# A change to a kernel

A Trainium2 kernel in Tile. Each change is traced through the code before it is run; then its result is given, and at the end why.

## The inputs

From the reference program:

~~~python
D_MODEL = 1024
BATCH = 1
SEQ = 2048
DEPTH = 1
DEC_BATCH = 8
DEC_SEQ = 8
PAST_LEN = 16384
PAGE_SIZE = 128
MIX_WIDTH = D_MODEL
SGU_WIDTH = MIX_WIDTH // 2
SGU_GROUPS = 8
SGU_GROUP_DIM = SGU_WIDTH // SGU_GROUPS
SGU_CHUNK = 128
RET_WIDTH = MIX_WIDTH - SGU_WIDTH
RET_HEADS = 4
RET_DK = RET_WIDTH // RET_HEADS
RET_DV = RET_WIDTH // RET_HEADS
RET_CHUNK = 128
ROPE_THETA = 10000.0
PLE_DIM = 256
RMS_EPS = 1e-6
LN_EPS = 1e-5
IN_WIDTH = 3 * SGU_WIDTH + RET_HEADS * (2 * RET_DK + 2 * RET_DV)
kernel_name = "hybrid_sgu_retention_decode_step"
_drawn_inputs = setup_inputs
def setup_inputs(seed: int = 0) -> dict:
    key = jax.random.key(seed)
    ks = jax.random.split(key, 16)
    f32 = jnp.float32
    nrm = lambda k, shape, s: jax.random.normal(k, shape, f32) * s
    return {
        "x_prompt": nrm(ks[0], (BATCH, SEQ, D_MODEL), 1.0),
        "x_sample": nrm(ks[1], (DEC_BATCH, DEC_SEQ, D_MODEL), 1.0),
        "state_ret": nrm(ks[2], (DEPTH, DEC_BATCH, RET_HEADS, RET_DK, RET_DV), 0.5),
        "p_prompt": nrm(ks[3], (DEPTH, BATCH, SEQ, PLE_DIM), 1.0),
        "p_sample": nrm(ks[4], (DEPTH, DEC_BATCH, DEC_SEQ, PLE_DIM), 1.0),
        "w_in": nrm(ks[5], (DEPTH, D_MODEL, IN_WIDTH), D_MODEL ** -0.5),
        "w_out": nrm(ks[6], (DEPTH, MIX_WIDTH, D_MODEL), MIX_WIDTH ** -0.5),
        "norm_pre": 1.0 + nrm(ks[7], (DEPTH, D_MODEL), 0.05),
        "norm_post": 1.0 + nrm(ks[8], (DEPTH, D_MODEL), 0.05),
        "sgu_w": nrm(ks[9], (DEPTH, SGU_GROUPS, SGU_CHUNK, SGU_CHUNK), SGU_CHUNK ** -0.5),
        "sgu_b": 1.0 + nrm(ks[10], (DEPTH, SGU_GROUPS, SGU_CHUNK), 0.1),
        "sgu_ln": 1.0 + nrm(ks[11], (DEPTH, SGU_WIDTH), 0.05),
        "ret_gn": 1.0 + nrm(ks[12], (DEPTH, RET_HEADS * RET_DV), 0.05),
        "w_ple_proj": nrm(ks[13], (DEPTH, PLE_DIM, D_MODEL), PLE_DIM ** -0.5),
        "w_ple_gate": nrm(ks[14], (DEPTH, D_MODEL, D_MODEL), D_MODEL ** -0.5),
    }
def setup_inputs(seed=0):
    import zlib
    import numpy as np
    out = dict(_drawn_inputs(seed))
    spreads = {}
    factors = {}
    for name, (base, spread) in spreads.items():
        noise = np.random.default_rng([zlib.crc32(name.encode()), seed]).standard_normal(out[name].shape)
        drawn = base * np.exp(spread * noise) if base else spread * noise
        out[name] = __import__('jax').numpy.asarray(drawn.astype(out[name].dtype))
    for name, factor in factors.items():
        out[name] = (out[name] * factor).astype(out[name].dtype)
    return out
~~~

## The kernel

This version passes the check below.

~~~python
import heapq
import math
from contextlib import ExitStack
import numpy as np
import concourse.bacc as bacc
import concourse.bass as bass
import concourse.tile as tile
from concourse import bass_utils, mybir
from concourse._compat import with_exitstack
F32 = mybir.dt.float32
F32R = mybir.dt.float32r
BF16 = mybir.dt.bfloat16
AF = mybir.ActivationFunctionType
ALU = mybir.AluOpType
ENG = mybir.EngineType
P = 128
D = 1024
KD = 8
NT = 16
TS = 64
SB = 8
SL = 8
PAST = 16384
HEADS = 4
DK = 128
G = 8
RMS_EPS = 1e-6
LN_EPS = 1e-5
GELU_C = math.sqrt(2.0 / math.pi)
GELU_A = 0.044715
SAMPLE = NT
GAMMA = [1.0 - 2.0 ** (-5.0 - h) for h in range(HEADS)]
PH_T = 102
PH_S = 112
PH_U = 74
PH_O = 136
LAG_L = 14
LAG_O = 30
LAG_D = 12
LAG_W = 14
WARM = 36
class Stream:
    def __init__(self):
        self.count = 0
        self.live = []
        self.seq = 0
        self.events = []
    def at(self, count, fn):
        self.seq += 1
        heapq.heappush(self.events, (count, self.seq, fn))
    def later(self, lag, fn):
        self.at(self.count + lag, fn)
    def start(self, gen, lag=0):
        self.seq += 1
        item = [self.count + lag, self.seq, gen]
        self.live.append(item)
        return item
    def _step(self, item):
        try:
            lag = next(item[2])
            item[0] = self.count + (lag or 0)
        except StopIteration:
            self.live.remove(item)
    def _due(self):
        while self.events and self.events[0][0] <= self.count:
            heapq.heappop(self.events)[2]()
    def tick(self):
        self.count += 1
        self._due()
        for item in sorted((i for i in self.live if i[0] <= self.count), key=lambda i: (i[0], i[1])):
            self.pe = False
            self._step(item)
            if self.pe:
                break
    def finish(self, item):
        while item in self.live:
            self._step(item)
    def drain(self):
        while self.live or self.events:
            self.tick()
@with_exitstack
def hybrid_step(ctx: ExitStack, tc: tile.TileContext, a: dict):
    nc = tc.nc
    V, S, GP, PE, SY = nc.vector, nc.scalar, nc.gpsimd, nc.tensor, nc.sync
    const = ctx.enter_context(tc.tile_pool(name="const", bufs=1))
    ring = ctx.enter_context(tc.tile_pool(name="ring", bufs=52))
    big = ctx.enter_context(tc.tile_pool(name="big", bufs=10))
    work = ctx.enter_context(tc.tile_pool(name="work", bufs=2))
    ps_main = ctx.enter_context(tc.tile_pool(name="ps_main", bufs=4, space=bass.MemoryType.PSUM))
    ps_side = ctx.enter_context(tc.tile_pool(name="ps_side", bufs=4, space=bass.MemoryType.PSUM))
    dram = ctx.enter_context(tc.tile_pool(name="dram", bufs=1, space=bass.MemoryType.DRAM))
    uid = [0]
    def name(s):
        uid[0] += 1
        return f"{s}_{uid[0]}"
    def wtile(shape, dt=F32):
        return ring.tile(shape, dt, tag="W", name=name("W"))
    def vtile(shape, dt=F32):
        return work.tile(shape, dt, tag="v2", name=name("v2"), bufs=8)
    def xtile(shape, dt=F32):
        return big.tile(shape, dt, tag="X", name=name("X"))
    def t2k(shape, dt=F32):
        return work.tile(shape, dt, tag="t2", name=name("t2"), bufs=10)
    def t1k(shape, dt=F32):
        return work.tile(shape, dt, tag="t1", name=name("t1"), bufs=11)
    def c4k(shape, dt=F32):
        return work.tile(shape, dt, tag="c4", name=name("c4"), bufs=2)
    def tiny(w):
        return work.tile([P, w], F32, tag="tiny", name=name("ti"), bufs=16)
    def zbank():
        return ps_main.tile([P, 512], F32, tag="z", name=name("z"))
    def sbank():
        return ps_side.tile([P, 512], F32, tag="s", name=name("s"))
    f = lambda ap: ap.bitcast(F32)
    specs = dict(npre=[P, KD], mask=[P, HEADS, P], tril=[P, P], cols=[P, 16], sbias=[P, G], sbias_s=[TS, G], mask_s=[TS, TS], maskb=[P, SB])
    cst = {k: const.tile(s, F32, name="c_" + k) for k, s in specs.items()}
    npre, mask, tril, cols, sbias, sbias_s, mask_s, maskb = (cst[k] for k in specs)
    SY.dma_start(out=npre, in_=a["npre"])
    wk = {False: cols[:, 0:4], True: cols[0:TS, 4:8]}
    epsd = {False: cols[:, 8:12], True: cols[0:TS, 12:16]}
    rsall = const.tile([P, NT + 1, 4], F32, name="rsall")
    nhalf = const.tile([P, 2], F32, name="nhalf")
    GP.memset(nhalf, -0.5)
    zero = const.tile([P, P], BF16, name="zero")
    GP.memset(zero, 0.0)
    warm = const.tile([P, 1], F32, name="warm")
    S.activation(out=warm, in_=nhalf[:, 0:1], func=AF.Tanh)
    mixT = [dram.tile([4 if t < NT else 2, P, KD, 32], F32, name=f"mixT{t}") for t in range(NT + 1)]
    x2T = [dram.tile([4 if t < NT else 2, P, KD, 32], F32, name=f"x2T{t}") for t in range(NT + 1)]
    x2d = [dram.tile([P if t < NT else TS, D], F32, name=f"x2d{t}") for t in range(NT + 1)]
    st = Stream()
    np_ = lambda t: TS if t == SAMPLE else P
    def store(dst, src, q=None):
        st.later(LAG_D, lambda: (q or SY).dma_start(out=dst, in_=src))
    def blocks(tile_, src, n):
        nk = src.shape[1] // P
        out = tile_.rearrange("p (b k r) -> p b k r", b=4, r=32)
        V.transpose(out=out.rearrange("p b k r -> p k b r"), in_=src.rearrange("p (k b r) -> p k b r", b=4, r=32))
        return out
    def scatter(dst, src, n, qu=None):
        def go(q):
            (qu or SY).dma_start(
                out=dst[q].rearrange("(b c) k r -> c b k r", b=4), in_=src[32 * q : 32 * q + 32]
            )
        for q in range(n // 32):
            st.later(LAG_D + 3 * q, lambda q=q: go(q))
    def mm(out, l, r, start, stop):
        st.pe = True
        PE.matmul(out, lhsT=l, rhs=r, start=start, stop=stop)
    def weight_pass(specs):
        table, steps = {}, []
        for spec in specs:
            cell = []
            def load(spec=spec, cell=cell):
                raw = wtile([P, 512])
                SY.dma_start(out=raw, in_=spec[2])
                cell.append(raw)
            def high(spec=spec, cell=cell):
                raw, sc = cell[0], spec[3]
                hi = wtile([P, 512], F32R)
                if sc is None:
                    S.copy(out=hi, in_=raw)
                else:
                    S.activation(out=hi, in_=raw, func=AF.Copy, scale=sc)
                cell.append(hi)
            def low(spec=spec, cell=cell):
                (raw, hi), sc = cell, spec[3]
                lo = wtile([P, 512], F32R)
                if sc is None:
                    V.tensor_tensor(out=lo, in0=raw, in1=f(hi), op=ALU.subtract)
                else:
                    V.scalar_tensor_tensor(out=lo, in0=raw, scalar=sc, in1=f(hi), op0=ALU.mult, op1=ALU.subtract)
                table[spec[0], spec[1]] = (hi, lo)
                cell.clear()
            steps.append((load, high, low))
        return table, steps
    def fill(steps, counts):
        for (load, high, low), c in zip(steps, counts):
            st.at(c - LAG_W, load)
            st.at(c, high)
            st.at(c + 3, low)
    def in_specs(groups):
        return [(g, k, a["w_in"][g, k], npre[:, k : k + 1]) for g in groups for k in range(KD)]
    def split_cols(raw, t, eng):
        if t == SAMPLE:
            cat = xtile([P, KD, P], F32R)
            hi, lo, ops = cat[:, :, 0:TS], cat[:, :, TS:P], (cat,)
        else:
            hi, lo = ops = xtile([P, KD, P], F32R), xtile([P, KD, P], F32R)
        if len(raw.shape) == 4:
            hi, lo = (o.rearrange("p k (a r) -> p a k r", r=32) for o in (hi, lo))
        S.copy(out=hi, in_=raw)
        yield 5
        eng.tensor_tensor(out=lo, in0=raw, in1=f(hi), op=ALU.subtract)
        return ops
    def load_xT(t):
        raw = xtile([P, KD, TS if t == SAMPLE else P])
        SY.dma_start(out=raw, in_=(a["xsT"] if t == SAMPLE else a["xT"][t]))
        return raw
    def load_tok(t):
        raw = xtile([P, D])
        SY.dma_start(out=raw[0 : np_(t)], in_=(a["xs"] if t == SAMPLE else a["x"][t]))
        return raw
    def main_mms(t, ops, table, g, ks, bank):
        out = []
        n = len(ks)
        for i, k in enumerate(ks):
            first, last = i == 0, i == n - 1
            if t == SAMPLE:
                out.append(lambda k=k, first=first: mm(bank[0], ops[0][0][:, k, :], table[g, k][0], first, False))
                out.append(lambda k=k, last=last: mm(bank[0], ops[0][0][:, k, :], table[g, k][1], False, last))
            else:
                out.append(lambda k=k, first=first: mm(bank[0], ops[0][0][:, k, :], table[g, k][0], first, False))
                out.append(lambda k=k: mm(bank[0], ops[0][0][:, k, :], table[g, k][1], False, False))
                out.append(lambda k=k, last=last: mm(bank[0], ops[0][1][:, k, :], table[g, k][0], False, last))
        return out
    def result_of(t, bank):
        yield 1
        if t != SAMPLE:
            return bank
        c = t2k([TS, 512])
        S.copy(out=c, in_=bank[TS:P, :])
        yield 3
        V.tensor_tensor(out=c, in0=bank[0:TS, :], in1=c, op=ALU.add)
        yield 3
        return c
    def rms_scale(out, ssq, n, scale):
        GP.tensor_scalar(out=out, in0=ssq, scalar1=scale, scalar2=RMS_EPS, op0=ALU.mult, op1=ALU.add)
        GP.tensor_tensor(out=out, in0=out, in1=nhalf[0:n, 0:1], op=ALU.pow)
    sgu = {}
    def sgu_weights():
        raw = xtile([P, G, P])
        SY.dma_start(out=raw, in_=a["sguT"])
        yield 20
        V.tensor_tensor(out=raw, in0=raw, in1=tril.unsqueeze(1).broadcast_to([P, G, P]), op=ALU.mult)
        hi, lo = c4k([P, G, P], F32R), c4k([P, G, P], F32R)
        yield 6
        S.copy(out=hi, in_=raw)
        yield 5
        V.tensor_tensor(out=lo, in0=raw, in1=f(hi), op=ALU.subtract)
        sgu["w"] = (hi, lo)
    def sgu_norm():
        lnw = work.tile([P, 512], F32, tag="lc", name="lnw", bufs=1)
        SY.dma_start(out=lnw, in_=a["sgu_ln"])
        sgu["ln"] = lnw
    def sgu_weights_sample():
        raw = t2k([TS, G, TS])
        SY.dma_start(out=raw, in_=a["sguT_s"])
        yield 16
        V.tensor_tensor(out=raw, in0=raw, in1=mask_s.unsqueeze(1).broadcast_to([TS, G, TS]), op=ALU.mult)
        sgu["ws"] = raw
    def gelu(src, t):
        n = np_(t)
        rs = rsall[0:n, t, 0:1]
        g = t2k([P, 512])[0:n]
        S.activation(out=g, in_=src, func=AF.Square, scale=rs)
        yield 4
        V.tensor_scalar(out=g, in0=g, scalar1=GELU_A, scalar2=1.0, op0=ALU.mult, op1=ALU.add)
        V.scalar_tensor_tensor(out=g, in0=src, scalar=rs, in1=g, op0=ALU.mult, op1=ALU.mult)
        yield 5
        S.activation(out=g, in_=g, func=AF.Tanh, scale=GELU_C)
        yield 4
        V.scalar_tensor_tensor(out=g, in0=g, scalar=1.0, in1=src, op0=ALU.add, op1=ALU.mult)
        return g
    sbatch = {}
    su_ = {}
    def s_post(t, part, bank):
        n = np_(t)
        src = yield from result_of(t, bank)
        rsh, s2 = rsall[0:n, t, 1:2], rsall[0:n, t, 2:3]
        b = t // 4
        if part == 0:
            w = yield from gelu(src, t)
            stt = tiny(6)[0:n]
            V.bn_stats(out=stt, in_=w)
            mv = tiny(2)[0:n]
            V.bn_aggr(out=mv, in_=stt)
            yield 5
            fc = tiny(1)[0:n]
            GP.tensor_tensor(out=fc, in0=mv[:, 1:2], in1=rsall[0:n, t, 3:4], op=ALU.add)
            GP.tensor_tensor(out=fc, in0=fc, in1=nhalf[0:n, 0:1], op=ALU.pow)
            yield 6
            V.tensor_scalar(out=w, in0=w, scalar1=mv[:, 0:1], scalar2=fc, op0=ALU.subtract, op1=ALU.mult)
            yield 2
            GP.tensor_tensor(out=w, in0=w, in1=sgu["ln"][0:n], op=ALU.mult)
            yield 7
            if t == SAMPLE:
                store(a["o_sguv"], w)
                sbatch["v", b] = w
            else:
                if t % 4 == 0:
                    sbatch["v", b] = tuple(
                        [[vtile([P, 2, 4, 64], F32R) for _ in range(4)] for _ in range(2)]
                    )
                his, los = sbatch["v", b]
                for q in range(4):
                    o = his[q][:, :, t % 4, :]
                    i = w.rearrange("p (g c) -> p g c", g=G)[:, 2 * q : 2 * q + 2, :]
                    S.copy(out=o, in_=i)
                    yield 1
                    GP.tensor_tensor(out=los[q][:, :, t % 4, :], in0=i, in1=f(o), op=ALU.subtract)
        elif part == 1:
            su_[t] = yield from gelu(src, t)
        else:
            th = t2k([P, 512])[0:n]
            S.activation(out=th, in_=src, func=AF.Tanh, scale=rsh)
            yield 4
            V.scalar_tensor_tensor(out=th, in0=th, scalar=1.0, in1=src, op0=ALU.add, op1=ALU.mult)
            if t == SAMPLE:
                uu = t2k([TS, 512])
            else:
                if t % 2 == 0:
                    sbatch["u", t // 2] = xtile([P, 2, 512])
                uu = sbatch["u", t // 2][:, t % 2, :]
            while t not in su_:
                yield 1
            V.scalar_tensor_tensor(out=uu, in0=su_.pop(t), scalar=s2, in1=th, op0=ALU.mult, op1=ALU.mult)
            if t == SAMPLE:
                st.start(sgu_sample(uu), 40)
            elif t % 4 == 3:
                st.start(sgu_batch(b), 40)
    def sgu_batch(b):
        whi, wlo = sgu["w"]
        vh, vl = sbatch.pop(("v", b))
        us = [sbatch.pop(("u", 2 * b + j)) for j in range(2)]
        for q in range(4):
            ps = sbank().rearrange("p (g t c) -> p g t c", g=2, t=4)
            for j in range(2):
                g = 2 * q + j
                mm(ps[:, j], whi[:, g, :], vh[q][:, j], True, False)
                yield 0
                mm(ps[:, j], whi[:, g, :], vl[q][:, j], False, False)
                yield 0
                mm(ps[:, j], wlo[:, g, :], vh[q][:, j], False, True)
                yield 0
            yield 1
            for j in range(2):
                g = 2 * q + j
                for h in range(2):
                    u = us[h][:, :, 64 * g : 64 * g + 64]
                    V.scalar_tensor_tensor(
                        out=u, in0=ps[:, j, 2 * h : 2 * h + 2, :], scalar=sbias[:, g : g + 1], in1=u,
                        op0=ALU.add, op1=ALU.mult,
                    )
        for h in range(2):
            yield 2
            for i in range(2):
                bt = blocks(t2k([P, 512]), us[h][:, i, :], P)
                scatter(mixT[4 * b + 2 * h + i][:, :, 0:4, :], bt, P)
                yield 2
    def sgu_sample(uu):
        v = sbatch.pop(("v", SAMPLE // 4))
        ps = sbank()
        for g in range(G):
            c = slice(64 * g, 64 * g + 64)
            mm(ps[0:TS, c], sgu["ws"][:, g, :], v[:, c], True, True)
            yield 0
        yield 1
        for g in range(G):
            c = slice(64 * g, 64 * g + 64)
            V.scalar_tensor_tensor(
                out=uu[:, c], in0=ps[0:TS, c], scalar=sbias_s[:, g : g + 1], in1=uu[:, c], op0=ALU.add, op1=ALU.mult
            )
        scatter(mixT[SAMPLE][:, :, 0:4, :], blocks(t2k([TS, 512]), uu, TS), TS)
    def rms_of_x(t, tok):
        n = np_(t)
        junk = xtile([P, D])[0:n]
        acc = tiny(1)[0:n]
        S.activation(out=junk, in_=tok[0:n], func=AF.Square, accum_out=acc)
        yield 6
        r = rsall[0:n, t, 0:1]
        GP.tensor_scalar(out=acc, in0=acc, scalar1=1.0 / D, scalar2=RMS_EPS, op0=ALU.mult, op1=ALU.add)
        GP.tensor_tensor(out=r, in0=acc, in1=nhalf[0:n, 0:1], op=ALU.pow)
        GP.tensor_scalar(out=rsall[0:n, t, 3:4], in0=acc, scalar1=4.0 * LN_EPS, scalar2=None, op0=ALU.mult)
        GP.tensor_scalar(out=rsall[0:n, t, 1:2], in0=r, scalar1=0.5, scalar2=None, op0=ALU.mult)
        GP.tensor_tensor(out=rsall[0:n, t, 2:3], in0=rsall[0:n, t, 1:2], in1=rsall[0:n, t, 1:2], op=ALU.mult)
    ret = {}
    def r_qk(t, pr, bank):
        base = st.count - 24
        n = np_(t)
        smp = t == SAMPLE
        src = (yield from result_of(t, bank))[0:n]
        rs = rsall[0:n, t, 0:1]
        cs = ret.pop(("cs", t))
        v8 = src.rearrange("p (x c) -> p x c", c=64)
        t1, t2 = t2k([P, 4, 2, 64])[0:n], t2k([P, 4, 2, 64])[0:n]
        cosb = cs[0:n, 0:64].unsqueeze(1).broadcast_to([n, 8, 64])
        sinb = cs[0:n, 64:128].unsqueeze(1).broadcast_to([n, 8, 64])
        V.scalar_tensor_tensor(out=t1.rearrange("p x y c -> p (x y) c"), in0=v8, scalar=rs, in1=cosb, op0=ALU.mult, op1=ALU.mult)
        V.scalar_tensor_tensor(out=t2.rearrange("p x y c -> p (x y) c"), in0=v8, scalar=rs, in1=sinb, op0=ALU.mult, op1=ALU.mult)
        yield 6
        qk = t2k([P, 4, 2, 64])[0:n]
        GP.tensor_tensor(out=qk[:, :, 0, :], in0=t1[:, :, 0, :], in1=t2[:, :, 1, :], op=ALU.subtract)
        GP.tensor_tensor(out=qk[:, :, 1, :], in0=t1[:, :, 1, :], in1=t2[:, :, 0, :], op=ALU.add)
        qk = qk.rearrange("p x y c -> p x (y c)")
        w = wk[smp][:, 2 * pr : 2 * pr + 2].unsqueeze(2).broadcast_to([n, 2, P])
        GP.tensor_tensor(out=qk[:, 2:4, :], in0=qk[:, 2:4, :], in1=w, op=ALU.mult)
        ret["k", t] = qk
        yield 10
        bt = blocks(t2k([P, 512])[0:n], qk.rearrange("p x c -> p (x c)"), n)
        qkT = dram.tile([n // 32, P, 4, 32], F32, tag=f"qkT{n}", name=name("qkT"), bufs=4)
        scatter(qkT, bt, n)
        yield max(0, base + PH_T - LAG_L - st.count)
        raw = t2k([P, n // 32, 4, 32])
        SY.dma_start(out=raw, in_=qkT.rearrange("a p k r -> p a k r"))
        yield LAG_L
        T = t2k([P, 4, n])
        S.copy(out=T.rearrange("p k (a r) -> p a k r", r=32), in_=raw)
        ret["T", t] = (T, st.count + 3)
    def r_vg(t, pr, bank):
        n = np_(t)
        base = st.count - 48
        src = (yield from result_of(t, bank))[0:n]
        rs, rsh = rsall[0:n, t, 0:1], rsall[0:n, t, 1:2]
        v = t1k([P, 2, P])[0:n]
        S.activation(out=v.rearrange("p h e -> p (h e)"), in_=src[:, 0:256], func=AF.Copy, scale=rs)
        g = t1k([P, 256])[0:n]
        S.activation(out=g, in_=src[:, 256:512], func=AF.Tanh, scale=rsh)
        yield 4
        V.scalar_tensor_tensor(out=g, in0=g, scalar=1.0, in1=src[:, 256:512], op0=ALU.add, op1=ALU.mult)
        yield 2
        GP.tensor_tensor(out=g, in0=g, in1=ret["gn"][0:n, 256 * pr : 256 * pr + 256], op=ALU.mult)
        yield max(0, base + PH_U - st.count)
        yield from (r_sample if t == SAMPLE else r_tile)(t, pr, v, g)
    def r_scores(t, msk):
        n = np_(t)
        while ("T", t) not in ret or st.count < ret["T", t][1]:
            yield 2
        T = ret["T", t][0]
        ps = sbank()[0:n, 0 : 2 * n].rearrange("p (h c) -> p h c", h=2)
        for h in range(2):
            mm(ps[:, h, :], T[:, 2 + h, :], T[:, h, :], True, True)
            yield 0
        yield 1
        s = t1k([P, 2, n])[0:n]
        V.tensor_tensor(out=s, in0=ps, in1=msk, op=ALU.mult)
        ret["S", t] = s
    def r_norm(t, pr, ps, g):
        n = np_(t)
        smp = t == SAMPLE
        yield 1
        stt = tiny(12).rearrange("p (h s) -> p h s", h=2)[0:n]
        mv = tiny(4).rearrange("p (h s) -> p h s", h=2)[0:n]
        for h in range(2):
            V.bn_stats(out=stt[:, h, :], in_=ps[:, h, :])
        for h in range(2):
            V.bn_aggr(out=mv[:, h, :], in_=stt[:, h, :])
        yield 3
        hs = slice(2 * pr, 2 * pr + 2)
        fc = tiny(2)[0:n]
        GP.tensor_tensor(out=fc, in0=mv[:, :, 1], in1=epsd[smp][:, hs], op=ALU.add)
        GP.tensor_tensor(out=fc, in0=fc, in1=nhalf[0:n], op=ALU.pow)
        GP.tensor_scalar(out=fc, in0=fc, scalar1=rsall[0:n, t, 1:2], scalar2=None, op0=ALU.mult)
        yield 6
        o = t1k([P, 2, P])[0:n]
        for h in range(2):
            V.tensor_scalar(
                out=o[:, h, :], in0=ps[:, h, :], scalar1=mv[:, h, 0:1], scalar2=fc[:, h : h + 1],
                op0=ALU.subtract, op1=ALU.mult,
            )
        yield 3
        GP.tensor_tensor(out=o, in0=o, in1=g.rearrange("p (h e) -> p h e", h=2), op=ALU.mult)
        yield 4
        bt = blocks(t1k([P, 256])[0:n], o.rearrange("p h e -> p (h e)"), n)
        scatter(mixT[t][:, :, 4 + 2 * pr : 6 + 2 * pr, :], bt, n)
    def r_tile(t, pr, v, g):
        base = st.count - PH_U
        qk = ret.pop(("k", t))
        pu = sbank()[:, 0:256].rearrange("p (h e) -> p h e", h=2)
        for h in range(2):
            mm(pu[:, h, :], qk[:, 2 + h, :], v[:, h, :], True, True)
            yield 0
        yield 1
        old = ret.pop("st", None)
        new = t1k([P, 2, P])
        if t == 0:
            S.copy(out=new, in_=pu)
        else:
            for h in range(2):
                V.scalar_tensor_tensor(
                    out=new[:, h, :], in0=old[:, h, :], scalar=GAMMA[2 * pr + h] ** P, in1=pu[:, h, :],
                    op0=ALU.mult, op1=ALU.add,
                )
        if t == NT - 1:
            yield 2
            for h in range(2):
                S.mul(out=new[:, h, :], in_=new[:, h, :], mul=GAMMA[2 * pr + h] ** -P)
            store(a["o_stp"][:, 2 * pr : 2 * pr + 2, :], new)
        else:
            ret["st"] = new
        yield max(0, base + PH_S - st.count)
        yield from r_scores(t, mask[:, 2 * pr : 2 * pr + 2, :])
        T = ret.pop(("T", t))[0]
        yield max(0, base + PH_O - st.count)
        s = ret.pop(("S", t))
        po = sbank()[:, 0:256].rearrange("p (h e) -> p h e", h=2)
        for h in range(2):
            if t > 0:
                mm(po[:, h, :], T[:, h, :], old[:, h, :], True, False)
                yield 0
            mm(po[:, h, :], s[:, h, :], v[:, h, :], t == 0, True)
            yield 0
        yield from r_norm(t, pr, po, g)
    def r_sample_state(pr):
        ret["maskq"] = wtile([P, SB, TS])
        SY.dma_start(out=ret["maskq"], in_=a["maskq"])
        for h in range(2):
            sts, split = [], []
            for q in range(2):
                s = wtile([P, 4, P])
                SY.dma_start(out=s, in_=a["state"][2 * pr + h, q])
                yield 20
                S.mul(out=s, in_=s, mul=GAMMA[2 * pr + h] ** SL)
                sts.append(s)
                for j in range(2):
                    c = wtile([P, 2, 2, P], F32R)
                    i = s[:, 2 * j : 2 * j + 2, :]
                    S.copy(out=c[:, :, 0, :], in_=i)
                    yield 3
                    V.tensor_tensor(out=c[:, :, 1, :], in0=i, in1=f(c[:, :, 0, :]), op=ALU.subtract)
                    split.append(c)
            yield 4
            ret["sst", h] = (sts, split)
    def masked_queries(qs):
        out = []
        for q in range(2):
            z = wtile([P, 4, 2, TS], F32R)
            for i in range(2):
                GP.tensor_tensor(
                    out=z[:, :, i, :],
                    in0=f(qs[:, i, :]).unsqueeze(1).broadcast_to([P, 4, TS]),
                    in1=ret["maskq"][:, 4 * q : 4 * q + 4, :],
                    op=ALU.mult,
                )
            out.append(z)
            yield 4
        return out
    def r_sample(t, pr, v, g):
        yield from r_scores(t, mask_s.unsqueeze(1).broadcast_to([TS, 2, TS]))
        T, qk = ret.pop(("T", t))[0], ret.pop(("k", t))
        zs = []
        for h in range(2):
            qs = wtile([P, 2, TS], F32R)
            S.copy(out=qs[:, 0, :], in_=T[:, h, :])
            yield 2
            V.tensor_tensor(out=qs[:, 1, :], in0=T[:, h, :], in1=f(qs[:, 0, :]), op=ALU.subtract)
            zs.append((yield from masked_queries(qs)))
        yield LAG_O
        s = ret.pop(("S", t))
        po = sbank().rearrange("p (h s e) -> p h s e", h=2, s=2)
        for h in range(2):
            split = ret["sst", h][1]
            for b in range(SB):
                z = zs[h][b // 4][:, b % 4].rearrange("p s r -> p (s r)")
                mm(po[:, h], z, split[b // 2][:, b % 2], b == 0, b == SB - 1)
                yield 0
                if b == 0:
                    mm(po[0:TS, h, 0, :], s[:, h, :], v[:, h, :], False, False)
                    yield 0
        yield 1
        o = t2k([TS, 2, 2, P])
        S.copy(out=o, in_=po[TS:P])
        yield 3
        V.tensor_tensor(out=o, in0=po[0:TS], in1=o, op=ALU.add)
        V.tensor_tensor(out=o[:, :, 0, :], in0=o[:, :, 0, :], in1=o[:, :, 1, :], op=ALU.add)
        yield from r_norm(t, pr, o[:, :, 0, :], g)
        kc, vc = wtile([P, 2, P], F32R), wtile([P, 4, P], F32R)
        k = qk[:, 2:4, :]
        S.copy(out=kc[0:TS], in_=k)
        S.copy(out=vc[0:TS, 0:2, :], in_=v)
        S.copy(out=vc[TS:P, 0:2, :], in_=v)
        yield 6
        V.tensor_tensor(out=kc[TS:P], in0=k, in1=f(kc[0:TS]), op=ALU.subtract)
        V.tensor_tensor(out=vc[0:TS, 2:4, :], in0=v, in1=f(vc[0:TS, 0:2, :]), op=ALU.subtract)
        yield 4
        def by_batch(n, i, q):
            z = wtile([P, 4, P], F32R)[0:n]
            GP.tensor_tensor(
                out=z,
                in0=f(vc[0:n, i, :]).unsqueeze(1).broadcast_to([n, 4, P]),
                in1=maskb[0:n, 4 * q : 4 * q + 4].unsqueeze(2).broadcast_to([n, 4, P]),
                op=ALU.mult,
            )
            return z.rearrange("p b e -> p (b e)")
        todo = [(h, q) for h in range(2) for q in range(2)]
        vz = {}
        for h, q in todo:
            vz[h, q] = []
            for n, i in ((P, h), (TS, 2 + h)):
                vz[h, q].append(by_batch(n, i, q))
                yield 8
        for h, q in todo:
            pu = sbank()
            zh, zl = vz.pop((h, q))
            mm(pu, kc[:, h, :], zh, True, False)
            yield 0
            mm(pu, kc[0:TS, h, :], zl, False, True)
            yield 1
            sts = ret["sst", h][0][q]
            flat = sts.rearrange("p b e -> p (b e)")
            V.tensor_tensor(out=flat, in0=pu, in1=flat, op=ALU.add)
            store(a["o_sts"][2 * pr + h, q], sts)
            yield 10
    class Unit:
        def __init__(self, kind, tiles, tables, pr=None):
            self.kind, self.tiles, self.tab, self.pr = kind, tiles, tables, pr
            self.raw, self.ops = {}, {}
            self.first = False
        def load(self):
            for t in self.tiles:
                if self.kind in ("S", "R"):
                    self.raw[t] = load_xT(t)
                    if self.kind == "R":
                        if t == SAMPLE:
                            st.start(r_sample_state(self.pr))
                        cs = work.tile([P, P], F32, tag="cs", name=name("cs"), bufs=3)
                        SY.dma_start(out=cs[0 : np_(t)], in_=a["cs"][t, 0 : np_(t)])
                        ret["cs", t] = cs
                    else:
                        self.raw["tok", t] = load_tok(t)
                else:
                    src = mixT if self.kind == "C1" else x2T
                    raw = xtile([P, np_(t) // 32, KD, 32])
                    SY.dma_start(out=raw, in_=src[t].rearrange("a p k r -> p a k r"))
                    self.raw[t] = raw
                    if self.kind == "C2":
                        p = t1k([P, 2, P])[:, :, 0 : np_(t)]
                        SY.dma_start(out=p, in_=(a["psT"] if t == SAMPLE else a["pT"][t]))
                        self.raw["p", t] = p
        def prep(self):
            for t in self.tiles:
                if self.kind in ("S", "R"):
                    self.ops[t] = yield from split_cols(self.raw[t], t, GP if self.kind == "S" else V)
                    if self.kind == "S":
                        yield 2
                        yield from rms_of_x(t, self.raw["tok", t])
                        if t == SAMPLE:
                            st.start(sgu_weights_sample())
                else:
                    if self.kind == "C2":
                        p = self.raw["p", t]
                        if t == SAMPLE:
                            pc = t1k([P, 2, P], F32R)
                            S.copy(out=pc[:, :, 0:TS], in_=p)
                            yield 2
                            V.tensor_tensor(out=pc[:, :, TS:P], in0=p, in1=f(pc[:, :, 0:TS]), op=ALU.subtract)
                            self.ops["p", t] = (pc,)
                        else:
                            ph, pl = t1k([P, 2, P], F32R), t1k([P, 2, P], F32R)
                            S.copy(out=ph, in_=p)
                            yield 2
                            V.tensor_tensor(out=pl, in0=p, in1=f(ph), op=ALU.subtract)
                            self.ops["p", t] = (ph, pl)
                    self.ops[t] = yield from split_cols(self.raw.pop(t), t, V)
        def begin(self):
            t = self.tiles[0]
            if self.kind == "C1":
                self.raw["tok", t] = load_tok(t)
            elif self.kind == "C2":
                x2 = xtile([P, D])[0 : np_(t)]
                SY.dma_start(out=x2, in_=x2d[t])
                self.raw["x2", t] = x2
        def main(self):
            kind, seq = self.kind, []
            def group(t, ops, g, ks, post, new_bank=zbank):
                bank = [None]
                mms = main_mms(t, ops, self.tab, g, ks, bank)
                first = mms[0]
                def begin():
                    bank[0] = new_bank()
                    first()
                out = [(c, None) for c in [begin] + mms[1:]]
                out[-1] = (out[-1][0], lambda: st.start(post(bank[0])))
                return out
            opsof = lambda key: _Lazy(self.ops, key)
            if kind == "S":
                for part in range(3):
                    per = [
                        group(t, opsof(t), part, range(KD), lambda b, t=t, part=part: s_post(t, part, b),
                              sbank if self.first and part == 1 else zbank)
                        for t in self.tiles
                    ]
                    if len(per) == 1:
                        seq += per[0]
                    else:
                        for k in range(KD):
                            for p in per:
                                seq += p[3 * k : 3 * k + 3]
            elif kind == "R":
                t, pr = self.tiles[0], self.pr
                seq += group(t, opsof(t), 3 + 2 * pr, range(KD), lambda b: r_qk(t, pr, b))
                seq += group(t, opsof(t), 4 + 2 * pr, range(KD), lambda b: r_vg(t, pr, b))
            elif kind == "C1":
                t = self.tiles[0]
                n = np_(t)
                acc = {}
                def post(g, bank):
                    src = (yield from result_of(t, bank))[0:n]
                    if g == 0:
                        acc["a"] = tiny(2)[0:n]
                    acc[g] = src
                    junk = t2k([P, 512])[0:n]
                    S.activation(out=junk, in_=src, func=AF.Square, accum_out=acc["a"][:, g : g + 1])
                    if g == 1:
                        yield 5
                        r = tiny(1)[0:n]
                        GP.tensor_tensor(out=r, in0=acc["a"][:, 0:1], in1=acc["a"][:, 1:2], op=ALU.add)
                        rms_scale(r, r, n, 1.0 / D)
                        yield 6
                        x2 = self.raw["tok", t][0:n]
                        for j in range(2):
                            c = slice(512 * j, 512 * j + 512)
                            w = t2k([P, 512])[0:n]
                            V.scalar_tensor_tensor(
                                out=w, in0=acc[j], scalar=r, in1=ret["npost"][0:n, c], op0=ALU.mult, op1=ALU.mult
                            )
                            yield 3
                            GP.tensor_tensor(out=x2[:, c], in0=x2[:, c], in1=w, op=ALU.add)
                        store(x2d[t], x2, S)
                        yield 12
                        bt = blocks(c4k([P, D])[0:n], x2, n)
                        scatter(x2T[t], bt, n, S)
                for g in range(2):
                    seq += group(t, opsof(t), g, range(KD), lambda b, g=g: post(g, b))
            else:
                t = self.tiles[0]
                n = np_(t)
                th = {}
                def post_gate(g, bank):
                    src = (yield from result_of(t, bank))[0:n]
                    w = t2k([P, 512])[0:n]
                    S.activation(out=w, in_=src, func=AF.Tanh, scale=0.5)
                    th[g] = w
                def post_ple(g, bank):
                    src = (yield from result_of(t, bank))[0:n]
                    while g not in th:
                        yield 1
                    yield 1
                    x2 = self.raw["x2", t]
                    c = slice(512 * g, 512 * g + 512)
                    V.scalar_tensor_tensor(out=th[g], in0=th[g], scalar=1.0, in1=src, op0=ALU.add, op1=ALU.mult)
                    V.scalar_tensor_tensor(out=x2[:, c], in0=th[g], scalar=0.5, in1=x2[:, c], op0=ALU.mult, op1=ALU.add)
                    store((a["o_ys"] if t == SAMPLE else a["o_y"][t])[:, c], x2[:, c])
                for g in range(2):
                    seq += group(t, opsof(t), ("g", g), range(KD), lambda b, g=g: post_gate(g, b))
                    seq += group(t, opsof(("p", t)), ("p", g), range(2), lambda b, g=g: post_ple(g, b))
            return seq
    class _Lazy:
        def __init__(self, d, k):
            self.d, self.k = d, k
        def __getitem__(self, i):
            return self.d[self.k] if i == 0 else None
    order = list(range(8)) + [SAMPLE] + list(range(8, NT))
    tabS, fillS = weight_pass(in_specs([1, 0, 2]))
    class Remap:
        def __getitem__(self, gk):
            return tabS[[1, 0, 2][gk[0]], gk[1]]
    tabR, stepsR = [], []
    for pr in range(2):
        tb, fl = weight_pass(in_specs([3 + 2 * pr, 4 + 2 * pr]))
        tabR.append(tb)
        stepsR.append(fl)
    tabC1, stepsC1 = weight_pass([(g, k, a["w_out"][g, k], None) for g in range(2) for k in range(KD)])
    c2 = []
    for g in range(2):
        c2 += [(("g", g), k, a["w_gate"][g, k], None) for k in range(KD)]
        c2 += [(("p", g), k, a["w_ple"][g, k], None) for k in range(2)]
    tabC2, stepsC2 = weight_pass(c2)
    unitsS = [Unit("S", [0, 1], Remap())] + [Unit("S", [t], Remap()) for t in order[2:]]
    unitsS[0].first = True
    unitsR = [[Unit("R", [t], tabR[pr], pr) for t in order] for pr in range(2)]
    unitsC1 = [Unit("C1", [t], tabC1) for t in order]
    unitsC2 = [Unit("C2", [t], tabC2) for t in order]
    units = unitsS + unitsR[0] + unitsR[1] + unitsC1 + unitsC2
    def length(u):
        if u.first:
            return 144
        full = u.tiles[0] != SAMPLE
        return {"S": 72 if full else 48, "R": 48 if full else 32, "C1": 48 if full else 32, "C2": 60 if full else 40}[u.kind]
    begin, c = {}, 0
    for u in units:
        begin[u] = c
        c += length(u)
    with tc.manual_schedule(engines={ENG.PE, ENG.SP, ENG.Activation, ENG.DVE, ENG.Pool}):
        idle = sbank()
        for _ in range(WARM):
            PE.matmul(idle[:, 0:P], lhsT=zero, rhs=zero, start=True, stop=True)
        u0 = units[0]
        for t in u0.tiles:
            u0.raw[t] = xtile([P, KD, P])
            u0.ops[t] = (xtile([P, KD, P], F32R), xtile([P, KD, P], F32R))
        def x_load(t, q):
            s = slice(2 * q, 2 * q + 2)
            SY.dma_start(out=u0.raw[t][:, s, :], in_=a["xT"][t, :, s, :])
        def x_split(t, q):
            s = slice(2 * q, 2 * q + 2)
            hi, lo = u0.ops[t]
            S.copy(out=hi[:, s, :], in_=u0.raw[t][:, s, :])
            GP.tensor_tensor(out=lo[:, s, :], in0=u0.raw[t][:, s, :], in1=f(hi[:, s, :]), op=ALU.subtract)
        for q in range(4):
            for j in range(2):
                x_load(u0.tiles[j], q)
                fillS[2 * q + j][0]()
                x_split(u0.tiles[j], q)
                fillS[2 * q + j][1]()
                fillS[2 * q + j][2]()
        def first_rms(t):
            tok = load_tok(t)
            st.start(rms_of_x(t, tok), 10)
        for j in range(16):
            st.at(5 * j, fillS[8 + j][0])
            st.at(5 * j + 14, fillS[8 + j][1])
            st.at(5 * j + 17, fillS[8 + j][2])
        st.at(14, lambda: first_rms(0))
        st.at(26, lambda: first_rms(1))
        st.at(36, sgu_norm)
        for j, key in enumerate(list(specs)[1:]):
            st.at(44 + 4 * j, lambda key=key: SY.dma_start(out=cst[key], in_=a[key]))
        st.start(sgu_weights(), 96)
        first8 = lambda u2: [begin[u2] + 12 * j for j in range(8)]
        fill(stepsR[0], [begin[unitsS[-1]] + 8 + 4 * j for j in range(8)] + [begin[unitsS[-1]] + 40 + 5 * j for j in range(8)])
        for steps, us in ((stepsR[1], unitsR[0]), (stepsC1, unitsR[1])):
            fill(steps, first8(us[-3]) + [begin[us[-1]] + 6 + 6 * j for j in range(8)])
        fill(stepsC2, [begin[unitsC1[-7]] + 40 * j for j in range(8)] + [begin[unitsC1[-1]] + c for c in (6, 12, *range(18, 66, 6), 70, 76)])
        for i, u in enumerate(units):
            if i + 2 < len(units):
                if i == 0:
                    st.at(60, units[1].load)
                    st.at(110, units[2].load)
                else:
                    units[i + 2].load()
            nxt = None
            if i + 1 < len(units):
                nxt = st.start(units[i + 1].prep(), 90 if i == 0 else 0)
            if u is unitsR[0][0]:
                ret["gn"] = work.tile([P, 512], F32, tag="lc", name="gnw", bufs=1)
                SY.dma_start(out=ret["gn"], in_=a["ret_gn"])
            if u is unitsC1[0]:
                ret["npost"] = c4k([P, D])
                SY.dma_start(out=ret["npost"], in_=a["npost"])
            assert st.count == begin[u]
            u.begin()
            for c, hook in u.main():
                c()
                if hook:
                    hook()
                st.tick()
            if nxt:
                st.finish(nxt)
        st.drain()
def host_layout(x_prompt, x_sample, state_ret, p_prompt, p_sample, w_in, w_out, norm_pre, norm_post,
                sgu_w, sgu_b, sgu_ln, ret_gn, w_ple_proj, w_ple_gate):
    c = np.ascontiguousarray
    A = lambda v: np.asarray(v)
    x = A(x_prompt)[0].reshape(NT, P, D)
    xs = A(x_sample).reshape(TS, D)
    arr = {}
    arr["x"] = c(x)
    arr["xs"] = c(xs)
    arr["xT"] = c(x.reshape(NT, P, KD, P).transpose(0, 3, 2, 1))
    arr["xsT"] = c(xs.reshape(TS, KD, P).transpose(2, 1, 0))
    w = A(w_in)[0]
    groups = [w[:, 0:512], w[:, 512:1024], w[:, 1024:1536]]
    for pr in range(2):
        q0, k0, v0, g0 = (1536 + 512 * i + 256 * pr for i in range(4))
        groups.append(np.concatenate([w[:, q0 : q0 + 256], w[:, k0 : k0 + 256]], axis=1))
        groups.append(np.concatenate([w[:, v0 : v0 + 256], w[:, g0 : g0 + 256]], axis=1))
    arr["w_in"] = c(np.stack([g.reshape(KD, P, 512) for g in groups]))
    cols2 = lambda m: c(A(m)[0].reshape(-1, P, 2, 512).transpose(2, 0, 1, 3))
    arr["w_out"], arr["w_gate"], arr["w_ple"] = cols2(w_out), cols2(w_ple_gate), cols2(w_ple_proj)
    arr["npre"] = c(A(norm_pre)[0].reshape(KD, P).T)
    rep = lambda v: c(np.tile(A(v)[0][None], (P, 1)))
    arr["npost"], arr["sgu_ln"], arr["ret_gn"] = rep(norm_post), rep(sgu_ln), rep(ret_gn)
    sw = A(sgu_w)[0]
    arr["sguT"] = c(sw.transpose(2, 0, 1))
    arr["sguT_s"] = c(np.tile(sw[:, :SL, :SL].transpose(2, 0, 1), (SB, 1, SB)))
    sb = A(sgu_b)[0]
    arr["sbias"] = c(sb.T)
    arr["sbias_s"] = c(np.tile(sb[:, :SL].T, (SB, 1)))
    s0 = A(state_ret)[0]
    arr["state"] = c(s0.reshape(2, 4, HEADS, DK, DK).transpose(2, 0, 3, 1, 4))
    arr["pT"] = c(A(p_prompt)[0, 0].reshape(NT, P, 2, P).transpose(0, 3, 2, 1))
    arr["psT"] = c(A(p_sample)[0].reshape(TS, 2, P).transpose(2, 1, 0))
    return arr
def constants():
    arr = {}
    ex = -np.arange(64, dtype=np.float32) / np.float32(64)
    inv = (10000.0 ** ex.astype(np.float64)).astype(np.float32)
    cs = np.zeros((NT + 1, P, P), np.float32)
    for t in range(NT + 1):
        pos = np.arange(P) + P * t if t < NT else PAST + np.arange(P) % SL
        ang = (pos.astype(np.float32)[:, None] * inv[None]).astype(np.float64)
        cs[t, :, 0:64], cs[t, :, 64:128] = np.cos(ang), np.sin(ang)
    arr["cs"] = cs
    j = np.arange(P)
    gam = np.array(GAMMA)
    tril = (j[:, None] <= j[None, :]).astype(np.float32)
    arr["tril"] = tril
    arr["mask"] = (tril[:, None, :] * gam[None, :, None] ** -P).astype(np.float32)
    s = np.arange(TS)
    same = s[:, None] // SL == s[None, :] // SL
    arr["mask_s"] = (same & (s[:, None] <= s[None, :])).astype(np.float32)
    arr["maskb"] = (j[:, None] % TS // SL == np.arange(SB)[None]).astype(np.float32)
    arr["maskq"] = np.ascontiguousarray(np.broadcast_to(arr["maskb"].T[None, :, 0:TS], (P, SB, TS)))
    cols = np.zeros((P, 16), np.float64)
    for o, (idx, cl, more) in enumerate(((j, P, P), (j % SL, SL, 0))):
        cols[:, 4 * o : 4 * o + 4] = gam[None] ** (more + cl - 1.0 - idx[:, None]) * DK ** -0.5
        cols[:, 8 + 4 * o : 12 + 4 * o] = LN_EPS / gam[None] ** (2.0 * (idx[:, None] - cl + 1.0))
    arr["cols"] = cols.astype(np.float32)
    return arr
OUTS = {
    "o_y": (NT, P, D),
    "o_ys": (TS, D),
    "o_stp": (DK, HEADS, DK),
    "o_sts": (HEADS, 2, DK, 4, DK),
    "o_sguv": (TS, 512),
}
def kernel(**inputs):
    arrays = host_layout(**inputs)
    arrays.update(constants())
    nc = bacc.Bacc("TRN2", target_bir_lowering=False, num_devices=1)
    aps = {}
    for k, v in arrays.items():
        aps[k] = nc.dram_tensor(k, v.shape, mybir.dt.from_np(v.dtype), kind="ExternalInput").ap()
    for k, shp in OUTS.items():
        aps[k] = nc.dram_tensor(k, shp, F32, kind="ExternalOutput").ap()
    with tile.TileContext(nc) as tc:
        hybrid_step(tc, aps)
    if not nc.is_finalized():
        nc.finalize()
    res = bass_utils.run_bass_kernel_spmd(nc, [arrays], core_ids=[0])
    out = res.results[0]
    y = np.asarray(out["o_y"]).reshape(1, NT * P, D)
    ys = np.asarray(out["o_ys"]).reshape(SB, SL, D)
    stp = np.ascontiguousarray(np.asarray(out["o_stp"]).transpose(1, 0, 2))[None, None]
    sts = np.asarray(out["o_sts"]).transpose(1, 3, 0, 2, 4).reshape(SB, HEADS, DK, DK)[None]
    v = np.asarray(out["o_sguv"]).reshape(1, SB, SL, 512)
    return y, ys, stp, np.ascontiguousarray(sts), v
~~~

## The check

Each version is built for the chip and then run in the instruction-level simulator with its race detector on. The run must end, and the outputs must be finite and agree with the reference within bounds. A version can fail by a data race, a semaphore race, a deadlock, NaN or inf, wrong values, a read of memory that it has not written, or a refusal by the build. The simulator fills memory that was never written with NaN and refuses most reads of bytes that still belong to an earlier tile. Tile gives a tile its slot at its first write; tiles of one tag take their slots in the order in which the code first writes them, while other ready work may be reordered; a deadlock over slots is found when the kernel is built.

## Change 1, to the kernel above

~~~diff
--- before.py
+++ after.py
@@ -30,15 +30,18 @@
 GELU_A = 0.044715
 SAMPLE = NT
 GAMMA = [1.0 - 2.0 ** (-5.0 - h) for h in range(HEADS)]
-PH_T = 102
-PH_S = 112
+PH_T = 104
+PH_S = 114
 PH_U = 74
-PH_O = 136
+PH_O = 138
 LAG_L = 14
 LAG_O = 30
 LAG_D = 12
 LAG_W = 14
 WARM = 36
+F_A = 7
+F_B = 20
+F_0 = 10
 class Stream:
     def __init__(self):
         self.count = 0
@@ -115,7 +118,6 @@
     specs = dict(npre=[P, KD], mask=[P, HEADS, P], tril=[P, P], cols=[P, 16], sbias=[P, G], sbias_s=[TS, G], mask_s=[TS, TS], maskb=[P, SB])
     cst = {k: const.tile(s, F32, name="c_" + k) for k, s in specs.items()}
     npre, mask, tril, cols, sbias, sbias_s, mask_s, maskb = (cst[k] for k in specs)
-    SY.dma_start(out=npre, in_=a["npre"])
     wk = {False: cols[:, 0:4], True: cols[0:TS, 4:8]}
     epsd = {False: cols[:, 8:12], True: cols[0:TS, 12:16]}
     rsall = const.tile([P, NT + 1, 4], F32, name="rsall")
@@ -364,9 +366,8 @@
         scatter(mixT[SAMPLE][:, :, 0:4, :], blocks(t2k([TS, 512]), uu, TS), TS)
     def rms_of_x(t, tok):
         n = np_(t)
-        junk = xtile([P, D])[0:n]
         acc = tiny(1)[0:n]
-        S.activation(out=junk, in_=tok[0:n], func=AF.Square, accum_out=acc)
+        S.activation(out=tok[0:n], in_=tok[0:n], func=AF.Square, accum_out=acc)
         yield 6
         r = rsall[0:n, t, 0:1]
         GP.tensor_scalar(out=acc, in0=acc, scalar1=1.0 / D, scalar2=RMS_EPS, op0=ALU.mult, op1=ALU.add)
@@ -737,10 +738,16 @@
                         yield 1
                     yield 1
                     x2 = self.raw["x2", t]
-                    c = slice(512 * g, 512 * g + 512)
-                    V.scalar_tensor_tensor(out=th[g], in0=th[g], scalar=1.0, in1=src, op0=ALU.add, op1=ALU.mult)
-                    V.scalar_tensor_tensor(out=x2[:, c], in0=th[g], scalar=0.5, in1=x2[:, c], op0=ALU.mult, op1=ALU.add)
-                    store((a["o_ys"] if t == SAMPLE else a["o_y"][t])[:, c], x2[:, c])
+                    w = 256 if t == order[-1] and g == 1 else 512
+                    for o in range(0, 512, w):
+                        h, c = slice(o, o + w), slice(512 * g + o, 512 * g + o + w)
+                        V.scalar_tensor_tensor(
+                            out=th[g][:, h], in0=th[g][:, h], scalar=1.0, in1=src[:, h], op0=ALU.add, op1=ALU.mult
+                        )
+                        V.scalar_tensor_tensor(
+                            out=x2[:, c], in0=th[g][:, h], scalar=0.5, in1=x2[:, c], op0=ALU.mult, op1=ALU.add
+                        )
+                        store((a["o_ys"] if t == SAMPLE else a["o_y"][t])[:, c], x2[:, c])
                 for g in range(2):
                     seq += group(t, opsof(t), ("g", g), range(KD), lambda b, g=g: post_gate(g, b))
                     seq += group(t, opsof(("p", t)), ("p", g), range(2), lambda b, g=g: post_ple(g, b))
@@ -766,7 +773,7 @@
         c2 += [(("g", g), k, a["w_gate"][g, k], None) for k in range(KD)]
         c2 += [(("p", g), k, a["w_ple"][g, k], None) for k in range(2)]
     tabC2, stepsC2 = weight_pass(c2)
-    unitsS = [Unit("S", [0, 1], Remap())] + [Unit("S", [t], Remap()) for t in order[2:]]
+    unitsS = [Unit("S", [0, 1, 2], Remap())] + [Unit("S", [t], Remap()) for t in order[3:]]
     unitsS[0].first = True
     unitsR = [[Unit("R", [t], tabR[pr], pr) for t in order] for pr in range(2)]
     unitsC1 = [Unit("C1", [t], tabC1) for t in order]
@@ -774,7 +781,7 @@
     units = unitsS + unitsR[0] + unitsR[1] + unitsC1 + unitsC2
     def length(u):
         if u.first:
-            return 144
+            return 216
         full = u.tiles[0] != SAMPLE
         return {"S": 72 if full else 48, "R": 48 if full else 32, "C1": 48 if full else 32, "C2": 60 if full else 40}[u.kind]
     begin, c = {}, 0
@@ -787,36 +794,37 @@
             PE.matmul(idle[:, 0:P], lhsT=zero, rhs=zero, start=True, stop=True)
         u0 = units[0]
         for t in u0.tiles:
-            u0.raw[t] = xtile([P, KD, P])
             u0.ops[t] = (xtile([P, KD, P], F32R), xtile([P, KD, P], F32R))
-        def x_load(t, q):
+        def x_part(t, q):
             s = slice(2 * q, 2 * q + 2)
-            SY.dma_start(out=u0.raw[t][:, s, :], in_=a["xT"][t, :, s, :])
-        def x_split(t, q):
-            s = slice(2 * q, 2 * q + 2)
+            raw = t1k([P, 2, P])
+            SY.dma_start(out=raw, in_=a["xT"][t, :, s, :])
             hi, lo = u0.ops[t]
-            S.copy(out=hi[:, s, :], in_=u0.raw[t][:, s, :])
-            GP.tensor_tensor(out=lo[:, s, :], in0=u0.raw[t][:, s, :], in1=f(hi[:, s, :]), op=ALU.subtract)
+            S.copy(out=hi[:, s, :], in_=raw)
+            GP.tensor_tensor(out=lo[:, s, :], in0=raw, in1=f(hi[:, s, :]), op=ALU.subtract)
         for q in range(4):
             for j in range(2):
-                x_load(u0.tiles[j], q)
-                fillS[2 * q + j][0]()
-                x_split(u0.tiles[j], q)
-                fillS[2 * q + j][1]()
-                fillS[2 * q + j][2]()
+                load, high, low = fillS[2 * q + j]
+                x_part(u0.tiles[j], q)
+                load()
+                if q == j == 0:
+                    SY.dma_start(out=npre, in_=a["npre"])
+                high()
+                low()
+            x_part(u0.tiles[2], q)
         def first_rms(t):
             tok = load_tok(t)
             st.start(rms_of_x(t, tok), 10)
         for j in range(16):
-            st.at(5 * j, fillS[8 + j][0])
-            st.at(5 * j + 14, fillS[8 + j][1])
-            st.at(5 * j + 17, fillS[8 + j][2])
-        st.at(14, lambda: first_rms(0))
-        st.at(26, lambda: first_rms(1))
-        st.at(36, sgu_norm)
+            st.at(F_A * j + F_0, fillS[8 + j][0])
+            st.at(F_A * j + F_B + F_0, fillS[8 + j][1])
+            st.at(F_A * j + F_B + F_0 + 3, fillS[8 + j][2])
+        for j in range(3):
+            st.at(24 + 14 * j, lambda j=j: first_rms(j))
+        st.at(66, sgu_norm)
         for j, key in enumerate(list(specs)[1:]):
-            st.at(44 + 4 * j, lambda key=key: SY.dma_start(out=cst[key], in_=a[key]))
-        st.start(sgu_weights(), 96)
+            st.at(90 + 5 * j, lambda key=key: SY.dma_start(out=cst[key], in_=a[key]))
+        st.start(sgu_weights(), 150)
         first8 = lambda u2: [begin[u2] + 12 * j for j in range(8)]
         fill(stepsR[0], [begin[unitsS[-1]] + 8 + 4 * j for j in range(8)] + [begin[unitsS[-1]] + 40 + 5 * j for j in range(8)])
         for steps, us in ((stepsR[1], unitsR[0]), (stepsC1, unitsR[1])):
@@ -825,13 +833,13 @@
         for i, u in enumerate(units):
             if i + 2 < len(units):
                 if i == 0:
-                    st.at(60, units[1].load)
-                    st.at(110, units[2].load)
+                    st.at(118, units[1].load)
+                    st.at(202, units[2].load)
                 else:
                     units[i + 2].load()
             nxt = None
             if i + 1 < len(units):
-                nxt = st.start(units[i + 1].prep(), 90 if i == 0 else 0)
+                nxt = st.start(units[i + 1].prep(), 136 if i == 0 else 0)
             if u is unitsR[0][0]:
                 ret["gn"] = work.tile([P, 512], F32, tag="lc", name="gnw", bufs=1)
                 SY.dma_start(out=ret["gn"], in_=a["ret_gn"])
~~~

### Trace

1. The hunks, in diff order.
- PH_T, PH_S and PH_O each rise by 2. F_A, F_B and F_0 are new.
- The `npre` DMA moves from the head into the q == j == 0 trip.
- `rms_of_x` squares `tok` in place, so one X tile (`junk`) goes.
- `post_ple` splits columns 512–1023 of the last tile into two 256-wide parts.
- The first S unit covers tiles 0, 1, 2 and is 216 long.
- `x_part` stages x in tag t1 instead of X.
- The times of weight fills, rms, `sgu_norm`, constants, `sgu_weights` and unit 1 and 2 loads and prep move.

2. Length and timeline. `main` of the first unit emits 3 parts × 8 k × 3 tiles × 3 matmuls = 216, matching `return 216`. Formerly 144 + 72 = 216 at the start of tile 3, so every later `begin` is unchanged and `assert st.count == begin[u]` holds.

3. Is `npre` read before it is written? `in_specs` only forms access patterns. The first reader is `high()` with `scale=sc`, emitted after `SY.dma_start(out=npre, ...)` in the same trip. Tile orders the read behind that DMA, so it closes.

4. Staging. Twelve `t1k([P, 2, P])` tiles of 1 KiB share 11 slots. The twelfth DMA waits for raw 1, whose readers are the first `S.copy` and `GP.tensor_tensor`. Both precede it in code and depend only on earlier SP transfers, so no cycle forms. The ops tiles are created t0, t1, t2 and first written in that order. All 24 slice writes (hi and lo, 3 tiles, 4 q) are emitted before the first matmul.

5. Weights. Entry 8+j loads at 7j+10, is rounded at 7j+30 and enters `table` at 7j+33. Part 1 needs k at 72+9k against 33+7k. Part 2 needs 144+9k against 89+7k. Last trip: 138 against 207. In the first unit tag W peaks near 46 + raw + hi + lo = 49 of 52.

6. rms before gelu. `first_rms(j)` runs at 24+14j, Square 10 later, `rsall` written 6 later: 40, 54, 68. The part 0 posts first read `rsall` at 67, 70 and 73. Tile 2 has 68 against 73. The in-place square is elementwise, and in the S kind `tok` has no later reader; C1 loads its own in `begin`.

7. Constants. `sgu_norm` at 66 sets `sgu["ln"]`, whose reader comes some 20 ticks into a post. `tril` loads at 95 and is read at 170. `mask`, `cols` and `mask_s` load by 115, ahead of the R units. `sgu["w"]` exists at about 181, and `sgu_batch(0)` starts at 333.

8. X tag, 10 slots. Are there moments with 11 live?
- Six ops tiles live to 207–215.
- The toks of tiles 0–2 live 24–34, 38–48 and 52–62.
- `units[1].load` at 118 gives 8; hi at 136 gives 9; lo at 141 gives 10 (raw and tok still held). Raw then ends, and tok ends at 143.
- The sgu raw at 150 makes 9 and ends at 181.
- `units[2].load` at 202: 6 + hi3 + lo3 + raw4 + tok4 = 10.
- u0 is first written at 215, when the matmuls on tiles 0 and 1 are already emitted: 7 live.
- At 216 raw5 and tok5; at 217 hi4; at 221 u1; at 222 lo4: hi3, lo3, raw4, tok4, raw5, tok5, hi4, lo4, u0, u1 = 10.
It never exceeds 10. From 216 on the pattern is the earlier one minus `junk`.

9. PSUM. Part 0 takes three z banks; part 1 takes three s banks beside the dead `idle`. Part 2 takes z again from 144, after the part 0 posts have made their last reads near 87. At 216 unit 1 takes the fourth z bank while three posts finish by about 222. Its next bank is at 240. No tag needs a fifth bank, and separate live tiles do not share a bank.

10. Three posts at 3-tick spacing. Tile 0 reaches `sbatch["v", b]` and `sbatch["u", 0]` before tile 1, since each follows the same lags. `("u", 1)` is created by tile 2 at 221, before tile 3 uses it. Tag t2 holds three `su_` and three `th`, below 10. Tag tiny holds about nine of 16.

11. PH shifts in R, tag t1 with 11 slots. For a tile beginning at b: v lives 49–141, g 49–155, `new` 77 to the next tile's 140, s 117–141, o 152–159, bt 159–180. Steady state peaks at 9. The dense place is the 32-long SAMPLE unit; set it at 0, with tile 7 at −48, tile 8 at 32, tile 9 at 80 and tile 10 at 128.
- SAMPLE: T ready at 99, s 103–163, po 153–170, o 185–192, bt 192–207, v 39–198, g 39–188.
- At 157–163: v of SAMPLE, 8, 9; g of the same; `new` of 7, 8, 9; s of SAMPLE and 8: 11.
- At 177 tile 10 adds v and g: 9 live, as v, s of tile 8 and `new` of tile 7 ended at 172–173. If PE contention in `tick` held v and s a few ticks longer, the sum would still be 11.
- At 185: v three, g four, `new` two, o of 8 and SAMPLE: 11. g of tile 8 ends at 187, before bt at 191.
The sum reaches 11 and not 12.

12. Other effects of the shift. `raw` of qkT is read at 90 at the earliest, after its last scatter at 62. T stays in t2 from 104 at the earliest to 140; tag t2 stays near half full. `po` keeps its bank for 138–152; no more than three or four s banks overlap. `r_scores` polls until T is ready, so a late T only delays it.

13. `post_ple`. For tile 15, g = 1, the parts are h = 0–255 and 256–511, c = 512–767 and 768–1023. All elements are covered once, `src[:, h]` is the single PSUM input, and `store` takes its slices as arguments, so the loop variables are not captured late.

14. Weighing. No fault was found. The riskiest access is the X allocation at 202 and 222, exactly 10 of 10, the latter closed by the ops tiles' last matmuls preceding 216; next is t1 at 11 of 11 around the SAMPLE unit. The forecast is that the version passes, the residual risk being a slot deadlock.

Verdict before the run: it passes the check (chance of passing: 85 in 100).

### Result

The version passed the check.

## Why change 1 passed

A near version read memory that it had not written, or went out of bounds:

~~~text
RuntimeError: Attempt to read data for sbuf tensor rsall_83 (id: 14) accessed memory that's uninitialized
~~~

From that version to this one (the hunks that bear on the fault; 6 others are left out):

~~~diff
--- before.py
+++ after.py
@@ -766,5 +774,5 @@
         c2 += [(("p", g), k, a["w_ple"][g, k], None) for k in range(2)]
     tabC2, stepsC2 = weight_pass(c2)
-    unitsS = [Unit("S", [0, 1], Remap())] + [Unit("S", [t], Remap()) for t in order[2:]]
+    unitsS = [Unit("S", [0, 1, 2], Remap())] + [Unit("S", [t], Remap()) for t in order[3:]]
     unitsS[0].first = True
     unitsR = [[Unit("R", [t], tabR[pr], pr) for t in order] for pr in range(2)]
@@ -787,36 +795,35 @@
         u0 = units[0]
         for t in u0.tiles:
-            u0.raw[t] = xtile([P, KD, P])
             u0.ops[t] = (xtile([P, KD, P], F32R), xtile([P, KD, P], F32R))
-        def x_load(t, q):
+        def x_part(t, q):
             s = slice(2 * q, 2 * q + 2)
-            SY.dma_start(out=u0.raw[t][:, s, :], in_=a["xT"][t, :, s, :])
-        def x_split(t, q):
-            s = slice(2 * q, 2 * q + 2)
+            raw = t1k([P, 2, P])
+            SY.dma_start(out=raw, in_=a["xT"][t, :, s, :])
             hi, lo = u0.ops[t]
-            S.copy(out=hi[:, s, :], in_=u0.raw[t][:, s, :])
-            GP.tensor_tensor(out=lo[:, s, :], in0=u0.raw[t][:, s, :], in1=f(hi[:, s, :]), op=ALU.subtract)
+            S.copy(out=hi[:, s, :], in_=raw)
+            GP.tensor_tensor(out=lo[:, s, :], in0=raw, in1=f(hi[:, s, :]), op=ALU.subtract)
         for q in range(4):
             for j in range(2):
-                x_load(u0.tiles[j], q)
-                fillS[2 * q + j][0]()
+                load, high, low = fillS[2 * q + j]
+                x_part(u0.tiles[j], q)
+                load()
                 if q == j == 0:
                     SY.dma_start(out=npre, in_=a["npre"])
-                x_split(u0.tiles[j], q)
-                fillS[2 * q + j][1]()
-                fillS[2 * q + j][2]()
+                high()
+                low()
+            x_part(u0.tiles[2], q)
         def first_rms(t):
             tok = load_tok(t)
             st.start(rms_of_x(t, tok), 10)
         for j in range(16):
-            st.at(5 * j, fillS[8 + j][0])
-            st.at(5 * j + 14, fillS[8 + j][1])
-            st.at(5 * j + 14 + 3, fillS[8 + j][2])
-        st.at(30, lambda: first_rms(0))
-        st.at(30+10, lambda: first_rms(1))
-        st.at(36, sgu_norm)
+            st.at(F_A * j + F_0, fillS[8 + j][0])
+            st.at(F_A * j + F_B + F_0, fillS[8 + j][1])
+            st.at(F_A * j + F_B + F_0 + 3, fillS[8 + j][2])
+        for j in range(3):
+            st.at(24 + 14 * j, lambda j=j: first_rms(j))
+        st.at(66, sgu_norm)
         for j, key in enumerate(list(specs)[1:]):
-            st.at(44 + 4 * j, lambda key=key: SY.dma_start(out=cst[key], in_=a[key]))
-        st.start(sgu_weights(), 96)
+            st.at(90 + 5 * j, lambda key=key: SY.dma_start(out=cst[key], in_=a[key]))
+        st.start(sgu_weights(), 150)
         first8 = lambda u2: [begin[u2] + 12 * j for j in range(8)]
         fill(stepsR[0], [begin[unitsS[-1]] + 8 + 4 * j for j in range(8)] + [begin[unitsS[-1]] + 40 + 5 * j for j in range(8)])
~~~

The place that could most easily break is the order in which the schedule emits `rms_of_x` and the first `gelu`. `gelu` reads `rsall[0:n, t, 0:1]` as `scale=rs`. Nothing makes it wait for the write: only the tick counts put the write first. That rule comes from the code.

In the near version, `st.at(30+10, lambda: first_rms(1))` with lag 10 puts tile 1's Square at 50 and, after `yield 6`, its `rsall` write at 56. Its first unit is `[0, 1]`, so tile 1's last part 0 matmul is number 47. The post steps at 48 and `gelu` is emitted at 49, seven ticks before the write. Tile 0 is only level: both fall at 46, and the rms generator, started earlier, is sorted first. So tile 1 is the likely reader; the message names `rsall_83` as uninitialized but not the instruction.

This version has `st.at(24 + 14 * j, ...)` and `Unit("S", [0, 1, 2], Remap())`. The writes come at 40, 54 and 68, the first reads at 67, 70 and 73. The narrowest margin is tile 2, five ticks. The X tag also fits at 10 of 10. On a chip the near version would have read whatever those bytes held; not run.

The trace in hindsight. The forecast was right. Step 6 decided it: it compared `rsall` writes at 40, 54, 68 with reads at 67, 70, 73, and a recount gives the same numbers. That is the very order the near version broke. The final step ranked the X and t1 slots as riskiest, while the near run points to `rsall`.

Step 7 says the reader of `sgu["ln"]` comes "some 20 ticks into a post"; for tile 0 it is 27, from 66 to 93, still after the load at 66.

The recounts of step 2 (216), step 5 (138 against 207, peak 49 in the first unit) and step 8 (10 live) hold. Step 11 gives times without the `break` in `tick`: tile 9's two state matmuls, due from 154, and tile 8's first `po` matmul, due at 170, share ticks with the SAMPLE unit's `po` matmuls, so `new` of tile 9 comes at 163, not 157, and `po` runs to 173, not 170; the sum still peaks at 11. The result settles the open slot-deadlock doubt, including t1 at 11 of 11, in the build only.

To carry over. When a hand-timed schedule moves a statistic's computation or changes how many tiles a unit holds, compute for each tile the tick of its write and of its first read, since a read emitted before the write waits for nothing.
